# A change to a kernel

A Trainium2 kernel in raw Bass. Each change is traced through the code before it is run; then its result is given, and at the end why.

## The inputs

From the reference program:

~~~python
D_MODEL = 1024
BATCH = 1
SEQ = 256
DEPTH = 2
CHUNK = 64
Q_BLOCK = 128
ROPE_THETA = 500000.0
NORM_EPS = 1e-6
N_MIXERS = 2
DA_HEADS = 8
DA_HEAD_DIM = D_MODEL // (2 * DA_HEADS)
DA_ROT = DA_HEAD_DIM // 4
MLA_HEADS = 16
MLA_Q_RANK = 384
MLA_KV_RANK = 256
MLA_NOPE = 64
MLA_ROPE = 32
MLA_V = 64
FFN_HIDDEN = 2816
CONV_WIDTH = 3
N_DA_LAYERS = (DEPTH + N_MIXERS - 1) // N_MIXERS
N_MLA_LAYERS = DEPTH // N_MIXERS
N_CONV_LAYERS = (DEPTH + N_MIXERS - 1) // N_MIXERS
N_ATTN_LAYERS = DEPTH // N_MIXERS
N_HEADS = 16
N_KV_HEADS = 4
HEAD_DIM = D_MODEL // N_HEADS
GROUP = N_HEADS // N_KV_HEADS
WINDOW = 128
BLOCK = 128
NEG_INF = -1e30
N_BUCKETS = 32
MAX_DISTANCE = 128
PEER_HEADS = 8
N_KEYS = 128
N_EXPERTS = N_KEYS * N_KEYS
PEER_TOPK = 16
QUERY_DIM = 256
SUB_DIM = QUERY_DIM // 2
PEER_CHUNK = 128
RMS_EPS = 1e-6
_drawn_inputs = setup_inputs
def setup_inputs(seed=0):
    out = dict(first_inputs(seed))
    for name, value in second_inputs(seed + 1).items():
        if name != "x":
            out[name + "_2"] = value
    return out
def setup_inputs(seed=0):
    import zlib
    import numpy as np
    out = dict(_drawn_inputs(seed))
    spreads = {}
    factors = {'attn_norm_g': 2.85,
     'ffn_norm_g': 4.421,
     'da_subln_g': 4.836,
     'mla_q_norm_g': 8.0,
     'mla_kv_norm_g': 8.0,
     'ffn_conv_b': 4.578,
     'final_norm_g': 4.127,
     'attn_norm_g_2': 8.0,
     'attn_sink_2': 8.0,
     'rel_bias_2': 8.0,
     'ffn_norm_g_2': 8.0,
     'peer_w_q_2': 3.814,
     'peer_subkeys_2': 3.816,
     'peer_u_2': 4.225,
     'peer_v_2': 3.794,
     'final_norm_g_2': 2.879}
    for name, (base, spread) in spreads.items():
        noise = np.random.default_rng([zlib.crc32(name.encode()), seed]).standard_normal(out[name].shape)
        drawn = base * np.exp(spread * noise) if base else spread * noise
        out[name] = __import__('jax').numpy.asarray(drawn.astype(out[name].dtype))
    for name, factor in factors.items():
        out[name] = (out[name] * factor).astype(out[name].dtype)
    return out
~~~

## The kernel

This version passes the check below. Parts that the changes do not touch are left out, as marked.

~~~python
from contextlib import ExitStack
import numpy as np
import concourse.bass as bass
from concourse import mybir
ALU = mybir.AluOpType
ACT = mybir.ActivationFunctionType
AX = mybir.AxisListType
F32 = mybir.dt.float32
F32R = mybir.dt.float32r
U32 = mybir.dt.uint32
P = 128
T = 256
# ... lines 13 to 80 left out
LEAD = 34
# ... lines 82 to 85 left out
def program(nc, I, consts, hot, laid_columns, laid_rows, out):
    plan = {}
    at = [0, 0]
    def linear(name, blocks, groups):
        plan[name] = (at[0], at[1])
# ... lines 91 to 97 left out
    linear("mla_in", 6, 2)
# ... lines 99 to 109 left out
    linear("gqa_qkv", 12, 3)
# ... lines 111 to 119 left out
    for b in range(2):
        sizes[plan["mla_in"][0] + 4 + b] = 4 * 160
# ... lines 122 to 129 left out
    def v_block(layer, i):
        B = plan[f"peer{layer}"][0] + LEAD
        if i < LEAD - 1:
            return B + i
        return B + 2 * i - LEAD + 2 - (1 if i == P - 1 else 0)
    with ExitStack() as ctx:
# ... lines 136 to 157 left out
        Ah = sb("Ah", [P, 2, T], F32R)
        Al = sb("Al", [P, 2, T], F32R)
# ... lines 160 to 164 left out
        gl = sb("gl", [P, 2, T])
        kept = sb("kept", [P, KEPT - IN_X - 16, T])
        Af = kept[:, 0:2, :]
# ... lines 168 to 191 left out
        def lead_row(layer, j):
# ... lines 193 to 199 left out
            return gl[:, j % 2, :]
        sems = {}
        def S(name):
            if name not in sems:
                sems[name] = ctx.enter_context(nc.semaphore(name))
            return sems[name]
        raw_in = [S(f"raw_in{i}") for i in range(RING)]
        hi_made, lo_made, split_used = S("hi_made"), S("lo_made"), S("split_used")
# ... lines 208 to 252 left out
        da.S, da.PT = view(12288, 16, 384), view(18432, 4, 384)
# ... lines 254 to 270 left out
        mla.S, mla.PT = view(17728, 16, 384), view(23872, 8, 384)
# ... lines 272 to 289 left out
        gqa.S, gqa.PT = view(7168, 16, 512), view(23552, 4, 512)
# ... lines 291 to 330 left out
        G = view(0, P, T)
# ... lines 332 to 338 left out
        for name, kcs in (("n0", 8), ("oda", 8), ("n1", 8), ("n2", 8), ("mcq", 3), ("mck", 2), ("omla", 8), ("n3", 8),
# ... lines 340 to 343 left out
        for i, (name, adds, j) in enumerate((("n0", 0, 0), ("n1", 4, 0), ("n2", 8, 1), ("n3", 12, 1), ("f0", 16, 2), ("n4", 20, 2),
                                             ("n5", 24, 3), ("n6", 28, 4), ("n7", 32, 4), ("f1", 36, 5))):
            norms[name] = (i, adds, j)
        halves = {name: 2 * n for n, name in enumerate(("n1", "n2", "n3", "n5", "n6", "n7", "f1"))}
        BEHIND = ("n0", "n2", "n6")
# ... lines 349 to 351 left out
        tcopies = {"da_qkv": 0, "mla_in": 6, "mla_uq": 8, "mla_ukv": 11, "gqa_qkv": 15}
# ... lines 353 to 360 left out
        def _(pe):
# ... lines 362 to 400 left out
            def rows_group(B, G0, per, ncol, k0=0, ex=0, behind=None):
                pair = 2 * (G0 % 2)
                kc, last = k0, k0 + sum(per) - 1
                for b, m in enumerate(per):
# ... lines 405 to 413 left out
                    i.then_inc(split_used, 1)
# ... lines 415 to 417 left out
            def cols_group(B, G0, ex=0):
                pair = 2 * (G0 % 2)
                for b in range(4):
# ... lines 421 to 427 left out
                    i.then_inc(split_used, 1)
                fresh[0] = None
            def paired_group(B, G0, ex=0):
                pair = 2 * (G0 % 2)
                for b in range(4):
# ... lines 433 to 440 left out
                    i.then_inc(split_used, 1)
                fresh[0] = None
            def wide(name, ah, al, kcs, within={}):
# ... lines 444 to 463 left out
                for kc in range(kcs - 2):
# ... lines 465 to 469 left out
                    i.then_inc(split_used, 1)
                if name in ("down0", "down1"):
                    pe.wait_ge(S("act_lo"), 11 * (int(name[-1]) + 1))
                for t in range(TT):
                    for h in range(2):
                        for kc in (kcs - 2, kcs - 1):
# ... lines 476 to 479 left out
                            if t and h:
                                i.then_inc(split_used, 1)
# ... lines 482 to 520 left out
            def attention(a, groups):
# ... lines 522 to 571 left out
                    for t in range(TT):
                        i = pe.matmul(PS[:, b, t * T:(t + 1) * T], anti,
                                      gqkv[:, t, (GQA_H + GQA_KV) * GQA_DH:(GQA_H + 2 * GQA_KV) * GQA_DH], start=True, stop=True)
                    i.then_inc(aux_full, 1)
                def pairs(s):
                    for j in new_pairs(a, s) if s < a.nsub else ():
                        pair(j)
                def step(s, paired=False):
                    if not paired:
                        pairs(s)
                    if s < a.nsub:
                        scores(s)
                    if 0 <= s - 5 < a.nsub:
                        turn_weights(s - 5)
                    if s == 7:
                        for g in groups:
                            acc_ready(g)
                        if a is gqa:
                            pe.wait_ge(S("v_turned"), 1)
                        if a is da:
                            pe.wait_ge(S("copied_act"), 6)
                            pe.wait_ge(S("copied_dve"), 6)
                    if s >= 7:
                        values(s - 7)
                    elif paired:
                        pairs(s + 1)
                    if a is not da and s >= a.nsub + 5:
                        turn_heads(a, (0,) if s == a.nsub + 5 else (1, 2), bank)
                def rest(first, paired=False):
                    for s in range(first, a.nsub + 7):
                        step(s, paired and s == first)
                    ao = S(f"{nm}_o_read")
                    acc_free[groups[-1]] = acc_free[groups[-1] - 1] = [(ao, 2 * DA_H if a is da else 4)]
                    bank_free[4] = [(ao, 2 * DA_H if a is da else 5)]
                return step, rest, pairs, turn_v
            def peer(layer):
                B, G0 = plan[f"peer{layer}"]
                a0 = layer * P
                h_summed, a_made = S("h_summed"), S("a_made")
                h0 = (P - LEAD) * layer - LEAD
                def hidden(i, ex=0, exa=0):
                    n = u_block(layer, i)
                    pe.wait_ge(lo_made, made(n) + ex)
                    if i >= LEAD + 2:
                        pe.wait_ge(h_summed, h0 + i - 1 + exa)
                    elif layer:
                        pe.wait_ge(h_summed, P - LEAD)
                    s = n % RING
                    both = PS[:, 6 + i % 2, :].rearrange("p (c t) -> p c t", c=2)
                    for k in range(KD):
                        if i == LEAD and k % 2 == 0:
                            pe.wait_ge(S("x_low"), 4 * layer + k // 2 + 1)
                        pe.matmul(both, hi[:, s, k * P:(k + 1) * P], xx[:, :, k, :], start=k == 0, stop=False)
                    for k in range(KD):
                        m = pe.matmul(both[:, 0, :], lo[:, s, k * P:(k + 1) * P], xh[:, k, :], start=False, stop=k == KD - 1)
                    m.then_inc(split_used, 1)
                def values(i, ex=0, exa=0):
                    n = v_block(layer, i)
                    pe.wait_ge(lo_made, made(n) + ex)
                    pe.wait_ge(a_made, a0 + i + 1 + exa)
                    s = n % RING
                    for t in range(TT):
                        for h in range(2):
                            ts = slice(t * P, (t + 1) * P)
                            w = slice(h * 512, (h + 1) * 512)
                            m = mm3(PS[:, 2 * ((G0 + h) % 2) + t, :], Ah[:, i % 2, ts], Al[:, i % 2, ts],
                                    hi[:, s, w], lo[:, s, w], i == 0, i == P - 1)
                            if i == P - 1 and not (t and h):
                                m.then_inc(part_summed, 1)
                    m.then_inc(split_used, 1)
                pe.wait_ge(S("lead_gelu"), LEAD * (layer + 1) - 1)
                for i in range(4):
                    values(i)
                for b in range(4, 8):
                    for s, v in bank_free[b]:
                        pe.wait_ge(s, v)
                with pe.Fori(0, (LEAD - 6) // 4, 1) as it:
                    for i in range(4, 8):
                        values(i, it * 4, it * 4)
                values(LEAD - 2)
                for i in (LEAD, LEAD + 1):
                    hidden(i)
                    values(i - 1)
                with pe.Fori(0, (P - LEAD - 2) // 4, 1) as it:
                    for i in range(LEAD + 2, LEAD + 6):
                        hidden(i, it * 8, it * 4)
                        values(i - 1, it * 8, it * 4)
                values(P - 1)
                for h in range(2):
                    acc_free[G0 + h] = [(x_new, xadds[f"peer{layer}"] + 3 + h)]
            def routing(layer):
                wq = f"wq{layer}"
                B, G0 = plan[wq]
                ra, rd = S("rq_act"), S("rq_dve")
                def scores(j):
                    pe.wait_ge(ra, 4 * layer + j + 1)
                    pe.wait_ge(rd, 4 * layer + j + 1)
# ... lines 669 to 684 left out
                def lead(j):
# ... lines 686 to 703 left out
                    m.then_inc(split_used, 1)
# ... lines 705 to 798 left out
            norm("n2")
            rows_linear("mla_in", [([2] * 4, 512, 0), ([4, 4], 160, 0)])
# ... lines 801 to 824 left out
            for layer in range(2):
                if layer:
                    norm("n6")
                    B, G1 = plan["gqa_qkv"]
                    G0 = plan["gqa_wo"][1]
                    step, rest, pairs, turn_v = attention(gqa, (G0, G0 + 1))
                    for g in range(3):
# ... lines 832 to 834 left out
                        acc_free[G1 + g] = [(s, tcopies["gqa_qkv"] + g + 1) for s in tcopy]
# ... lines 836 to 846 left out
        def _(act):
            cp = nc.scalar
            def split(B, size=BLK, ex=0):
                s = B % RING
                act.wait_ge(raw_in[s], landed[B] + 4 * ex)
                if B >= RING:
                    act.wait_ge(split_used, B - RING + 1 + ex)
                cp.activation(hi[:, s, 0:size], raw[:, s, 0:size], ACT.Copy).then_inc(hi_made, 1)
            nxt = [0]
            def splits_to(B):
                while nxt[0] < B:
                    split(nxt[0], sizes.get(nxt[0], BLK))
                    nxt[0] += 1
            def turned(name, gain, first=0, ks=None):
                base, kcs = xt[name]
                for k in range(kcs) if ks is None else ks:
                    if k % 2 == 0:
                        act.wait_ge(aux_full, aux_at[(name, k // 2)])
                        b = aux_bank[(name, k // 2)]
                    sc = 1.0 if gain is None else (pT[:, gain + k:gain + k + 1] if isinstance(gain, int) else gain)
                    cp.activation(xh[:, first + k, :], PS[:, b, (k % 2) * T:(k % 2 + 1) * T], ACT.Copy,
                                  scale=sc).then_inc(xt_hi, 1)
            def norm(name, gain=None):
                i, adds, j = norms[name]
                def scale(t):
                    act.wait_ge(S("rstd_made"), 2 * i + t + 1)
                    cp.activation(XS[:, t, 512:D], X[:, t, 512:D], ACT.Copy, scale=rstd[:, t:t + 1]).then_inc(xs_made, 1)
                def root(t):
                    act.wait_ge(S("half_summed"), halves[name] + t + 1)
                    act.wait_ge(sq_made, 4 * i + 2 * t + 2)
                    cp.activation(ss[:, 6 + t:7 + t], ss[:, 2 * t + 1:2 * t + 2], ACT.Sqrt, bias=eps_half[:, t:t + 1]).then_inc(rt_made, 1)
                whole = name not in ("f0", "f1") + BEHIND
                if not adds:
                    act.wait_ge(S("set_up"), 1)
                cp.activation(small[:, 58:59], ss[:, 4:5], ACT.Sqrt)
                for q, (t, w) in enumerate(quarters):
                    if adds:
                        act.wait_ge(x_new, adds - 3 + q)
                    elif q % 2 == 0:
                        act.wait_ge(S(f"x_in{t}"), 16)
                    cp.activation(XS[:, t, w], X[:, t, w], ACT.Square, scale=0.5 * D ** -0.5,
                                  accum_out=ss[:, q:q + 1]).then_inc(sq_made, 1)
                    if q == (2 if name in ("n6", "f1") else 1):
                        root(0)
                    if q == 2 and whole:
# ... lines 892 to 897 stand in the diff
                if whole:
                    scale(1)
                if gain is not None:
                    turned(name, gain)
            def two_norms(gain):
                i = norms["f0"][0]
                def root_both(t):
                    act.wait_ge(ms_made, 2 * i + 2 * t + 2)
                    cp.activation(rt2[:, t:t + 1], ms2[:, t:t + 1], ACT.Sqrt).then_inc(rt_made, 1)
                def scale(t):
                    act.wait_ge(S("rstd_made"), 2 * i + t + 1)
                    cp.activation(XS[:, t, 512:D], XS[:, t, 512:D], ACT.Copy, scale=rs2[:, t:t + 1]).then_inc(xs_made, 1)
                cp.activation(small[:, 58:59], ss[:, 4:5], ACT.Sqrt)
                for q, (t, w) in enumerate(quarters):
                    act.wait_ge(x_new, norms["f0"][1] - 3 + q)
                    cp.activation(junk[:, t, w], X[:, t, w], ACT.Square, scale=0.5 * D ** -0.5,
                                  accum_out=ss[:, q:q + 1]).then_inc(sq_made, 1)
                    act.wait_ge(S("y_made"), q + 1)
                    cp.activation(junk2[:, t, w], XS[:, t, w], ACT.Square, scale=0.5 * D ** -0.5,
                                  accum_out=sy[:, q:q + 1]).then_inc(sq_made, 1)
                    if q == 1:
                        root_both(0)
                scale(0)
                root_both(1)
                scale(1)
                turned("n4", gain)
                for t in range(TT):
                    cp.activation(ss[:, 6 + t:7 + t], ss[:, 4 + t:5 + t], ACT.Sqrt).then_inc(rt_made, 1)
            def rows_copy(name, g, G0, size, dst, bank_ex=0, ex=0):
                cp.copy(dst(0), PS[:, 2 * (G0 % 2), 0:size]).then_inc(S("copied_act"), 1)
            def attention(a):
                nm = a.name
                w_all = P * len(a.blocks)
                def soft(s):
# ... lines 932 to 1002 left out
            def after(B):
                act.wait_ge(split_used, B)
# ... lines 1005 to 1028 left out
            def qkv_copy(g, it=0):
                ex = it * 2
                act.wait_ge(split_used, B + 4 * g + 4 + ex * 4)
# ... lines 1032 to 1060 left out
            def ffn(layer, nm, gain):
# ... lines 1062 to 1065 left out
                def conv_a(g, it=0):
                    act.wait_ge(split_used, B + 4 * g + 4 + it * 8)
# ... lines 1068 to 1104 left out
            norm("n2", G_ATTN + KD)
            def rows_linear(name, groups, dst, after=(), normed=None):
# ... lines 1107 to 1113 left out
                def copy(g):
                    act.wait_ge(split_used, ends[g])
# ... lines 1116 to 1129 left out
            copies = tcopies["mla_in"]
# ... lines 1131 to 1141 left out
            rows_linear("mla_in", [([2] * 4, 512, 0), ([4, 4], 160, 0)],
                        lambda t, g: proj[:, t, 0:512] if g == 0 else proj[:, t, 512:672], {0: q_part}, "n2")
# ... lines 1144 to 1152 left out
            for g in range(4):
                act.wait_ge(split_used, B + g + 1)
# ... lines 1155 to 1163 left out
            for g in range(6):
                if g < 5:
                    splits_to(B + 4 * g + 8)
                if g < 2:
                    act.wait_ge(split_used, B + 4 * g + 4)
# ... lines 1169 to 1182 left out
            def routing(layer):
# ... lines 1184 to 1192 left out
                for g in range(4):
                    if g < 3:
                        splits_to(B + 4 * g + 8)
                    act.wait_ge(split_used, B + 4 * g + 4)
# ... lines 1197 to 1201 left out
                def lead(j):
                    act.wait_ge(split_used, u_block(layer, j) + 1)
# ... lines 1204 to 1218 left out
                def batch(b):
                    act.wait_ge(aux_full, n0 + b + 1)
                    src = PS[:, 4 + (n0 + b) % 4, :].rearrange("p (t i) -> p t i", t=4)
                    dst = G[:, :, 4 * b:4 * b + 4].rearrange("p i t -> p t i")
# ... lines 1223 to 1241 left out
            def peer(layer, lead):
                B, _ = plan[f"peer{layer}"]
                a0 = layer * P
                M = B + LEAD
                h0 = LEAD * layer
                def gelu(i, exa=0):
                    act.wait_ge(S("h_summed"), (P - LEAD) * layer + i - LEAD + 1 + exa)
                    cp.activation(gl[:, i % 2, :], gl[:, i % 2, :], ACT.Gelu).then_inc(S("gelu_made"), 1)
                def lead_high(i, ex=0):
                    act.wait_ge(S("lead_weighed"), h0 + i + 1 + ex)
                    if i >= 2:
                        act.wait_ge(split_used, v_block(layer, i - 2) + 1 + ex)
                    g = G[:, bass.ds(i + ex, 1), :].rearrange("p a b -> p (a b)")
                    cp.activation(Ah[:, i % 2, :], g, ACT.Copy).then_inc(S("lead_high"), 1)
# ... lines 1256 to 1285 left out
            B, G0 = plan["gqa_qkv"]
            def group_copy(g):
                act.wait_ge(split_used, B + 4 * g + 4)
# ... lines 1289 to 1311 left out
        def _(dve):
# ... lines 1313 to 1324 left out
            def split(B, size=BLK, ex=0):
                s = B % RING
                dve.wait_ge(hi_made, made(B) + ex)
                V.tensor_tensor(lo[:, s, 0:size], raw[:, s, 0:size], hi[:, s, 0:size].bitcast(F32),
                                ALU.subtract).then_inc(lo_made, 1)
# ... lines 1330 to 1338 left out
            def exp_small(x, n, ni, r, p):
                link(V.tensor_scalar(x, x, -87.0, 88.0, ALU.max, ALU.min))
                link(V.tensor_scalar(n, x, 1.0 / float(np.log(2.0)), 12582912.0, ALU.mult, ALU.add))
                link(V.tensor_scalar(n, n, 12582912.0, None, ALU.subtract))
# ... lines 1343 to 1356 left out
            def splits_to(B):
                while nxt[0] < B:
                    split(nxt[0], sizes.get(nxt[0], BLK))
                    nxt[0] += 1
            def turned(name, gain, first=0, ks=None):
                base, kcs = xt[name]
                for k in range(kcs) if ks is None else ks:
# ... lines 1364 to 1367 left out
                    if gain is None:
                        i = V.tensor_tensor(xl[:, first + k, :], src, xhk, ALU.subtract)
                    else:
                        g = pT[:, gain + k:gain + k + 1] if isinstance(gain, int) else gain
                        i = V.scalar_tensor_tensor(xl[:, first + k, :], src, g, xhk, ALU.mult, ALU.subtract)
# ... lines 1373 to 1381 left out
                    V.tensor_scalar(ss[:, 4 + t:5 + t], ss[:, 2 * t:2 * t + 1], ss[:, 2 * t + 1:2 * t + 2], EPS / 4, ALU.add,
                                    ALU.add).then_inc(ms_made, 1)
            def half_sum(name, t):
                dve.wait_ge(sq_made, 4 * norms[name][0] + 2 * t + 1)
                V.tensor_scalar(eps_half[:, t:t + 1], ss[:, 2 * t:2 * t + 1], EPS / 4, None, ALU.add).then_inc(S("half_summed"), 1)
            def root(name, t):
                i, adds, j = norms[name]
                dve.wait_ge(ms_made, 2 * i + t + 1)
                dve.wait_ge(rt_made, 2 * i + t + 1)
                rsqrt_one(ss[:, 4 + t:5 + t], ss[:, 6 + t:7 + t], rstd[:, t:t + 1], rstd[:, 2 + t:3 + t]).then_inc(S("rstd_made"), 1)
            def scaled(name, t):
                i, adds, j = norms[name]
                dve.wait_ge(S("rstd_made"), 2 * i + t + 1)
                if name == "f1":
                    dve.wait_ge(S("gain_in"), 32)
                    for w in ((slice(0, 512), slice(512, D)) if t else (slice(0, D),)):
                        V.scalar_tensor_tensor(XS[:, t, w], X[:, t, w], rstd[:, t:t + 1], fing[:, w], ALU.mult,
                                               ALU.mult).then_inc(S("final_made"), 1)
                else:
                    V.tensor_scalar(XS[:, t, 0:512], X[:, t, 0:512], rstd[:, t:t + 1], None, ALU.mult).then_inc(xs_made, 1)
            def add_x(name, B_end, then, gain):
                _, G0 = plan[name]
                if "peer" in name:
                    dve.wait_ge(S("x_back"), 16 * (int(name[-1]) + 1))
                for q, (t, w) in enumerate(quarters):
                    if q < 3:
                        dve.wait_ge(part_summed, 3 * list(xadds).index(name) + q + 1)
                    else:
                        mean(then, 0)
                        if "peer" not in name:
                            root(then, 0)
                        dve.wait_ge(split_used, B_end)
                    V.tensor_tensor(X[:, t, w], X[:, t, w], PS[:, 2 * ((G0 + q % 2) % 2) + t, :], ALU.add).then_inc(x_new, 1)
                    if q % 2:
# ... lines 1416 to 1421 stand in the diff
                    root(then, 1)
                    return
                if "peer" in name:
                    root(then, 0)
                scaled(then, 0)
                mean(then, 1)
                root(then, 1)
                scaled(then, 1)
                if gain is not None:
                    turned(then, gain)
            def two_norms(gain):
                i, adds, _ = norms["f0"]
                _, G0 = plan["down1"]
                def add(q):
                    t, w = quarters[q]
                    if q < 3:
                        dve.wait_ge(part_summed, 3 * list(xadds).index("down1") + q + 1)
                    else:
                        dve.wait_ge(split_used, plan["down1"][0] + FT)
                    V.tensor_tensor(X[:, t, w], X[:, t, w], PS[:, 2 * ((G0 + q % 2) % 2) + t, :], ALU.add).then_inc(x_new, 1)
                    dve.wait_ge(x_new, adds - 3 + q)
                    V.tensor_tensor(XS[:, t, w], X[:, t, w], fing[:, w], ALU.mult).then_inc(S("y_made"), 1)
                def means(t):
                    dve.wait_ge(sq_made, 4 * i + 4 * t + 3)
                    V.tensor_scalar(ss[:, 4 + t:5 + t], ss[:, 2 * t:2 * t + 1], ss[:, 2 * t + 1:2 * t + 2], EPS / 4, ALU.add,
                                    ALU.add).then_inc(ms_made, 1)
                    dve.wait_ge(ms_made, 2 * i + 2 * t + 1)
                    link(V.tensor_scalar(tmp2[:, t:t + 1], ss[:, 4 + t:5 + t], EPS, sy[:, 2 * t:2 * t + 1], ALU.mult, ALU.add))
                    dve.wait_ge(sq_made, 4 * i + 4 * t + 4)
                    V.tensor_tensor(ms2[:, t:t + 1], tmp2[:, t:t + 1], sy[:, 2 * t + 1:2 * t + 2], ALU.add).then_inc(ms_made, 1)
                def root_both(t):
                    dve.wait_ge(rt_made, 2 * i + t + 1)
                    rsqrt_one(ms2[:, t:t + 1], rt2[:, t:t + 1], rs2[:, t:t + 1], tmp2[:, t:t + 1]).then_inc(S("rstd_made"), 1)
                def scale(t):
# ... lines 1456 to 1485 left out
            def rope(x1, x2, cos, sin, t1, t2, o1=None, o2=None):
# ... lines 1487 to 1489 left out
                last([V.tensor_tensor(o1, o1, t2, ALU.subtract), V.tensor_tensor(o2, o2, t1, ALU.add)])
# ... lines 1491 to 1625 left out
            def qkv_copy(g, it=0):
                dve.wait_ge(split_used, B + 4 * g + 4 + it * 8)
# ... lines 1628 to 1636 left out
            def parameters():
# ... lines 1638 to 1645 left out
                link(V.tensor_tensor(neg_lam, lam_sum[:, 1:2], lam_sum[:, 0:1], ALU.subtract))
# ... lines 1647 to 1689 left out
            def ffn(layer):
# ... lines 1691 to 1714 left out
                def lo_out(g, it=0):
                    dve.wait_ge(S("act_hi"), base + g + 1 + it * 2)
                    V.tensor_tensor(actL[:, bass.ds(2 * g + it * 4, 2), :].rearrange("p a b -> p (a b)"), prod[:, g % 2, :],
                                    actH[:, bass.ds(2 * g + it * 4, 2), :].rearrange("p a b -> p (a b)").bitcast(F32),
                                    ALU.subtract).then_inc(S("act_lo"), 1)
# ... lines 1720 to 1746 left out
                wide(f"down{layer}", 22, *(("f0", G_CONV2) if layer else ("n2", G_ATTN + KD)))
            ffn(0)
            def rows_linear(name, groups, dst, after=(), normed=None):
# ... lines 1750 to 1757 left out
                for g in range(len(groups)):
                    if g + 1 < len(groups):
                        one(g + 1)
                    dve.wait_ge(split_used, ends[g])
# ... lines 1762 to 1778 left out
            def q_part():
                dve.wait_ge(S("copied_act"), tcopies["mla_in"] + 1)
                scaled_part(0, 0, MLA_QR)
                splits_to(plan["mla_uq"][0] + 1)
            rows_linear("mla_in", [([2] * 4, 512, 0), ([4, 4], 160, 0)],
                        lambda t, g: proj[:, t, 0:512] if g == 0 else proj[:, t, 512:672], {0: q_part}, "n2")
# ... lines 1785 to 1788 left out
            dve.wait_ge(S("copied_act"), tcopies["mla_in"] + 2)
# ... lines 1790 to 1811 left out
            for g in range(4):
                dve.wait_ge(split_used, B + g + 1)
# ... lines 1814 to 1828 left out
            for g in range(6):
# ... lines 1830 to 1836 left out
                if g in (2, 3):
                    dve.wait_ge(S("mix_read"), 2)
                    dve.wait_ge(split_used, B + 4 * g + 4)
# ... lines 1840 to 1849 left out
                if g >= 4:
                    if g == 5:
                        splits_to(plan["cout"][0] + RING - 1)
                    dve.wait_ge(split_used, B + 4 * g + 4)
# ... lines 1854 to 1860 left out
                    V.tensor_tensor(actL[:, half, :], cvY[:, g - 4], actH[:, half, :].bitcast(F32), ALU.subtract).then_inc(S("mix_lo"), 1)
            wide("cout", 8, "n5", G_FFN2)
            def routing(layer):
# ... lines 1864 to 1881 left out
                for g in range(4):
                    if g < 3:
                        splits_to(B + 4 * g + 8)
                    dve.wait_ge(split_used, B + 4 * g + 4)
# ... lines 1886 to 1904 left out
                V.tensor_tensor(cand2[:, :, :, 0:TOPK], tv, tv[:, :, :, 0:1].to_broadcast([P, TT, PH, TOPK]), ALU.subtract).then_inc(step, 1)
# ... lines 1906 to 1911 left out
                for r, step_p, first in ((ra, TOPK, 0), (rb, CUT, WHOLE * TOPK - WHOLE * CUT)):
                    link(V.tensor_scalar(r, tpf, 1.0 / step_p, -first / step_p - (step_p - 1) / (2.0 * step_p), ALU.mult, ALU.add))
                    link(V.tensor_scalar(r, r, whole, None, ALU.add))
                    link(V.tensor_scalar(r, r, whole, None, ALU.subtract))
# ... lines 1916 to 1919 left out
                V.tensor_tensor(rb, tpf, rows_end[:, 0], ALU.subtract).then_inc(S("places_made"), 1)
# ... lines 1921 to 1958 left out
                              .to_broadcast([P, 5, P]))
                    V.tensor_tensor(first, iota5, chosen, ALU.is_equal).then_inc(hot, 1)
                    for k in range(3):
                        t = 4 * b + k + 4 * ex
                        V.tensor_scalar(oh[:, b % HOTS, 1, (k + 1) * P:(k + 2) * P], iota, selT[:, 0, bass.ds(t, 1)],
                                        selT[:, 2, bass.ds(t, 1)], ALU.is_equal, ALU.mult).then_inc(hot, 1)
                for b in range(HOTS):
                    batch(b)
                with dve.Fori(0, 64 // HOTS - 1, 1) as it:
                    for b in range(HOTS, 2 * HOTS):
                        batch(b, it * HOTS)
            def peer(layer):
                B, _ = plan[f"peer{layer}"]
                M = B + LEAD
                dve.wait_ge(S("dense_read"), 64 * (layer + 1))
                def weigh_lead(i):
                    dve.wait_ge(S("lead_gelu"), LEAD * layer + i + 1)
                    V.tensor_tensor(G[:, i, :], G[:, i, :], lead_row(layer, i), ALU.mult).then_inc(S("lead_weighed"), 1)
                def x_low(n):
                    w = slice(2 * n, 2 * n + 2)
                    V.tensor_tensor(xl[:, w, :], xw[:, w, :], xh[:, w, :].bitcast(F32),
                                    ALU.subtract).then_inc(S("x_low"), 1)
                for i in range(8):
                    weigh_lead(i)
                split(M)
                for p in (1, 2):
                    for i in range(4 * p + 4, 4 * p + 8):
                        weigh_lead(i)
                    split(M + p)
                for p in range(3, LEAD - 13):
                    weigh_lead(p + 13)
                    split(M + p)
                for n in range(4):
                    x_low(n)
                    split(M + LEAD - 13 + n)
                def add_parts(i, ex=0):
                    dve.wait_ge(split_used, u_block(layer, i) + 1 + 2 * ex)
                    dve.wait_ge(S("a_made"), P * layer + i - 1 + ex)
                    V.tensor_reduce(gl[:, i % 2, :], PS[:, 6 + i % 2, :].rearrange("p (c t) -> p t c", c=2), AX.X,
                                    ALU.add).then_inc(S("h_summed"), 1)
                for p in range(LEAD - 9, LEAD + 3):
                    split(M + p)
                p0 = LEAD + 3
                with dve.Fori(0, (P - LEAD - 2) // 2, 1) as it:
                    for x in range(2):
                        add_parts(LEAD + x, it * 2)
                        split(M + p0 + 2 * x, BLK, it * 4)
                        split(M + p0 + 2 * x + 1, BLK, it * 4)
# ... lines 2007 to 2012 stand in the diff
                add_x(f"peer{layer}", B + 2 * P, *(("f1", None) if layer else ("n6", G_ATTN2)))
            routing(0)
            peer(0)
            clear_keys(gqa)
            B, G0 = plan["gqa_qkv"]
            copies = tcopies["gqa_qkv"]
            rows = S("gqa_rows_ready")
            def group_copy(g):
                dve.wait_ge(split_used, B + 4 * g + 4)
                dve.wait_ge(S("rstd_made"), 2 * norms["n6"][0] + 2)
                V.tensor_scalar(gqkv[:, 1, qkv_cols[g]:qkv_cols[g] + 512], PS[:, 2 * ((G0 + g) % 2) + 1, :], rstd[:, 1:2], None,
                                ALU.mult).then_inc(S("copied_dve"), 1)
            def both_copied(g):
                dve.wait_ge(S("copied_act"), copies + g + 1)
                dve.wait_ge(S("copied_dve"), copies + g + 1)
            one, rest = attention(gqa)
            splits_to(B + 8)
            group_copy(0)
            both_copied(0)
            last([V.tensor_copy(kdup[:, t], gqkv[:, t, D:D + GQA_KV * GQA_DH].rearrange("p (g d) -> p g d", d=GQA_DH)
                                .unsqueeze(2).to_broadcast([P, GQA_KV, 2, GQA_DH])) for t in range(TT)])
            V.tensor_copy(small[:, 5:6], neg_lam).then_inc(rows, 1)
            splits_to(B + 12)
            group_copy(1)
            both_copied(1)
            V.tensor_copy(small[:, 5:6], neg_lam).then_inc(rows, 1)
            for s in range(3):
                one(s)
            group_copy(2)
            both_copied(2)
            V.tensor_copy(small[:, 5:6], neg_lam).then_inc(rows, 1)
            rest(3)
            wide("gqa_wo", 8, "n7", G_FFN2 + KD)
            routing(1)
            peer(1)
        @block.gpsimd
        def _(pool):
# ... lines 2050 to 2065 left out
            for layer in range(2):
                if layer:
                    attention(gqa)
                a0 = layer * P
                pool.wait_ge(split_used, plan[f"wq{layer}"][0] + 16)
                for n in range(4):
                    w = slice(2 * n, 2 * n + 2)
                    nc.gpsimd.tensor_tensor(xw[:, w, :], xl[:, w, :].bitcast(F32), xh[:, w, :].bitcast(F32),
                                            ALU.add).then_inc(S("x_whole"), 1)
                pool.wait_ge(S("places_made"), layer + 1)
                st = seltmp[1]
                for m in range(DVE_KEYS, TOPK):
                    nc.gpsimd.tensor_scalar(st[:, :, :, m], tijf[:, 1].rearrange("p t h k -> p (t h) k"), float(m), None,
                                            ALU.is_equal).then_inc(S("keys_compared"), 1)
                pool.wait_ge(S("keys_compared"), (TOPK - DVE_KEYS) * (layer + 1))
                keys = sif.rearrange("p t (h c) k -> p (t h) c k", c=2)[:, :, 1, DVE_KEYS:]
                nc.gpsimd.tensor_tensor(st[:, :, :, DVE_KEYS:], st[:, :, :, DVE_KEYS:],
                                        keys.unsqueeze(2).to_broadcast([P, TT * PH, TOPK, TOPK - DVE_KEYS]),
                                        ALU.mult).then_inc(S("keys_picked"), 1)
                def lead_low(i, ex=0):
                    pool.wait_ge(S("lead_high"), LEAD * layer + i + 1 + ex)
                    if i >= 2:
                        pool.wait_ge(split_used, v_block(layer, i - 2) + 1 + ex)
                    g = G[:, bass.ds(i + ex, 1), :].rearrange("p a b -> p (a b)")
                    nc.gpsimd.tensor_tensor(Al[:, i % 2, :], g, Ah[:, i % 2, :].bitcast(F32), ALU.subtract).then_inc(S("a_made"), 1)
                def weigh(i, ex=0):
                    pool.wait_ge(S("gelu_made"), (P - LEAD) * layer + i - LEAD + 1 + ex)
                    pool.wait_ge(split_used, v_block(layer, i - 2) + 1 + 2 * ex)
                    s = i % 2
                    g = G[:, bass.ds(i + ex, 1), :].rearrange("p a b -> p (a b)")
                    nc.gpsimd.tensor_tensor(Af[:, s, :], gl[:, s, :], g, ALU.mult).then_inc(S("a_raw"), 1)
                    nc.gpsimd.tensor_tensor(Ah[:, s, :], gl[:, s, :], g, ALU.mult).then_inc(S("a_raw"), 1)
                    pool.wait_ge(S("a_raw"), 2 * ((P - LEAD) * layer + i - LEAD) + 2 + 2 * ex)
                    nc.gpsimd.tensor_tensor(Al[:, s, :], Af[:, s, :], Ah[:, s, :].bitcast(F32), ALU.subtract).then_inc(S("a_made"), 1)
                lead_low(0)
                lead_low(1)
                with pool.Fori(0, (LEAD - 2) // 2, 1) as it:
                    for i in (2, 3):
                        lead_low(i, it * 2)
                weigh(LEAD)
# ... lines 2106 to 2112 stand in the diff
                sp.dma_start(X[:, t, :], I["x"][0][t * P:(t + 1) * P, :]).then_inc(S(f"x_in{t}"), 16)
                if t == 0:
                    sp.dma_start(con[:, 0:P], consts[:, 0:P]).then_inc(S("ident_in"), 16)
            sp.dma_start(pT[:, 0:KD], laid_columns[:, 0:KD]).then_inc(S("first_gain_in"), 16)
            def load(dst, src):
                sp.dma_start(dst, src).then_inc(params_in, 16)
            def parameters():
                sp.dma_start(pT[:, KD:], laid_columns[:, KD:]).then_inc(S("columns_in"), 16)
                load(con[:, P:], consts[:, P:])
                load(lamv, laid_rows[:, 0:4 * DA_DH].rearrange("o (k d) -> o k d", d=DA_DH).to_broadcast([P, 4, DA_DH]))
                load(sinks, laid_rows[:, 4 * DA_DH:].to_broadcast([P, GQA_H]))
                load(subg, I["da_subln_g"].rearrange("l (p o) -> p (l o)", o=1))
                load(hotv[0:BUCKETS + 1, :], hot[:, 0:512])
                load(relv[0:BUCKETS, :], I["rel_bias_2"])
                load(relv[BUCKETS:BUCKETS + 1, :], hot[BUCKETS:BUCKETS + 1, 512:])
            def block_in(B, src, ex=0, shape=None):
                s = B % RING
                if B >= RING:
                    if B - RING in leads:
                        sp.wait_ge(split_used, B - RING + 1)
                    else:
                        sp.wait_ge(lo_made, made(B - RING) + ex)
                n = 1
                for d in src.shape[1:]:
                    n *= d
                dst = raw[:, s, 0:n]
                if len(src.shape) == 3:
                    dst = dst.rearrange("p (a b) -> p a b", a=src.shape[1])
                elif len(src.shape) == 4:
                    dst = dst.rearrange("p (a b c) -> p a b c", a=src.shape[1], b=src.shape[2])
                sp.dma_start(dst, src).then_inc(raw_in[s], 16)
            def tiles(w):
                return w.rearrange("(k p) n -> p k n", p=P)
            def wide(name, w, kcs):
# ... lines 2147 to 2149 left out
            def ffn(layer):
# ... lines 2151 to 2153 left out
                def group(it):
                    for b in range(4):
                        s = (B + b) % RING
                        sp.wait_ge(lo_made, made(B + b - RING) + it * 4)
# ... lines 2158 to 2160 left out
                        sp.dma_start(dst, src).then_inc(raw_in[s], 16)
                with sp.Fori(0, 11, 1) as it:
# ... lines 2163 to 2177 left out
            B = plan["mla_in"][0]
# ... lines 2179 to 2193 left out
            sp.wait_ge(split_used, plan["up1"][0] + 44)
            sp.dma_start(fing, I["final_norm_g"].unsqueeze(0).to_broadcast([P, D])).then_inc(S("gain_in"), 16)
            even("cin", I["conv_w_in_2"][0], 6, (2, 3, 4, 5, 0, 1))
            wide("cout", I["conv_w_out_2"][0], KD)
            def peer(layer):
                B = plan[f"peer{layer}"][0]
                u, v = I["peer_u_2"][layer], I["peer_v_2"][layer]
                def u_in(i, ex=0, exb=0):
                    block_in(u_block(layer, i), u[bass.ds(i * P + ex * P, P), :], exb)
                def v_in(i, ex=0, exb=0):
                    block_in(v_block(layer, i), v[bass.ds(i * P + ex * P, P), :], exb)
                for i in range(LEAD):
                    u_in(i)
                    if i == 0:
                        sp.wait_ge(xs_made, 4 * norms["n7" if layer else "n5"][2] + 4)
                        sp.dma_start(aside, X[:, :, :]).then_inc(S("x_aside"), 16)
                for i in range(4):
                    v_in(i)
                with sp.Fori(0, (LEAD - 6) // 4, 1) as it:
                    for i in range(4, 8):
                        v_in(i, it * 4, it * 4)
                v_in(LEAD - 2)
                sp.wait_ge(S("lead_weighed"), LEAD * layer + KEPT)
                sp.wait_ge(S("x_aside"), 16 * (layer + 1))
                sp.dma_start(X[:, :, :], aside).then_inc(S("x_back"), 16)
                with sp.Fori(0, (P - LEAD) // 2, 1) as it:
                    for i in (LEAD, LEAD + 1):
                        u_in(i, it * 2, it * 4)
                        v_in(i - 1, it * 2, it * 4)
                v_in(P - 1)
            even("wq0", I["peer_w_q_2"][0], 4)
            peer(0)
            even("gqa_qkv", I["attn_w_qkv_2"][0], 3, (2, 0, 1))
            sp.wait_ge(split_used, plan["gqa_qkv"][0] + 4)
            sp.wait_ge(S("table_out"), 16)
            for n in range(1, 4):
                bias_heads(sp, n)
            wide("gqa_wo", I["attn_w_o_2"][0], KD)
            even("wq1", I["peer_w_q_2"][1], 4)
            peer(1)
            sp.wait_ge(S("a_made"), 2 * P)
            sp.dma_start(fing, I["final_norm_g_2"].unsqueeze(0).to_broadcast([P, D])).then_inc(S("gain_in"), 16)
            sp.wait_ge(S("gain_in"), 32)
_INS = ["x", "attn_norm_g", "ffn_norm_g", "da_w_qkv", "da_lam_q1", "da_lam_k1", "da_lam_q2", "da_lam_k2",
        "da_subln_g", "da_w_o", "mla_w_in", "mla_q_norm_g", "mla_kv_norm_g", "mla_w_uq", "mla_w_ukv", "mla_w_o",
        "ffn_w_up", "ffn_conv_w", "ffn_conv_b", "ffn_w_down", "final_norm_g", "conv_norm_g_2", "conv_w_in_2",
        "conv_w_2", "conv_w_out_2", "attn_norm_g_2", "attn_w_qkv_2", "attn_sink_2", "attn_w_o_2", "rel_bias_2",
        "ffn_norm_g_2", "peer_w_q_2", "peer_subkeys_2", "peer_u_2", "peer_v_2", "final_norm_g_2"]
_COLUMNS = ["attn_norm_g", "ffn_norm_g", "mla_q_norm_g", "mla_kv_norm_g", "conv_norm_g_2", "attn_norm_g_2", "ffn_norm_g_2",
            "conv_w_2", "ffn_conv_w", "ffn_conv_b"]
_ROWS = ["da_lam_q1", "da_lam_q2", "da_lam_k1", "da_lam_k2", "attn_sink_2"]
def kernel(**inputs):
    import concourse.bacc as bacc
    from concourse.bass_utils import run_bass_kernel_spmd
    nc = bacc.Bacc("TRN2", target_bir_lowering=False, num_devices=1, dynamic_dma_scratch_size=1024)
    arrays, I = {}, {}
    for name in _INS:
        if name in _COLUMNS or name in _ROWS:
            continue
        a = np.asarray(inputs[name])
        if name == "peer_u_2":
            a = a.reshape(2, P, P, KD, P).transpose(0, 1, 4, 3, 2).reshape(2, P * P, D)
        if name == "peer_subkeys_2":
            a = a.reshape(2, 2 * PH, P, P).transpose(0, 3, 1, 2)
        a = np.ascontiguousarray(a)
        arrays["in_" + name] = a
        I[name] = nc.dram_tensor("in_" + name, a.shape, mybir.dt.from_np(a.dtype), kind="ExternalInput").ap()
    columns = [np.asarray(inputs[name]).reshape(-1, P) for name in _COLUMNS[:-2]]
    for l in range(2):
        columns += [np.asarray(inputs[name])[l].reshape(-1, P) for name in _COLUMNS[-2:]]
    rows = [np.asarray(inputs[name]).reshape(1, -1) for name in _ROWS]
    laid = []
    for name, a in (("laid_columns", np.concatenate(columns).T), ("laid_rows", np.concatenate(rows, axis=1))):
        arrays[name] = np.ascontiguousarray(a)
        laid.append(nc.dram_tensor(name, a.shape, F32, kind="ExternalInput").ap())
    packed, hot = shape_constants()
    arrays["shape_constants"], arrays["bucket_rows"] = packed, hot
    c = nc.dram_tensor("shape_constants", packed.shape, F32, kind="ExternalInput").ap()
# ... lines 2272 to 2276 left out
~~~

## The check

Each version is built for the chip and then run in the instruction-level simulator with its race detector on. The run must end, and the outputs must be finite and agree with the reference within bounds. A version can fail by a data race, a semaphore race, a deadlock, NaN or inf, wrong values, a read of memory that it has not written, or a refusal by the build. The simulator fills memory that was never written with NaN and refuses most reads of bytes that still belong to an earlier tile.

## Change 1, to the kernel above

~~~diff
--- before.py
+++ after.py
@@ -892,6 +892,7 @@
                         scale(0)
                 if name in BEHIND:
                     turned(name, gain)
+                    splits_to(plan["mla_in" if name == "n2" else "gqa_qkv"][0] + 4)
                     root(1)
                     return
                 root(1)
@@ -1416,6 +1417,7 @@
                         half_sum(then, t)
                 if then in BEHIND:
                     turned(then, gain)
+                    splits_to(B_end + 4)
                     mean(then, 1)
                     if "peer" in name:
                         root(then, 0)
@@ -2007,6 +2009,15 @@
                 add_parts(P - 2)
                 split(B + 2 * P - 1)
                 add_parts(P - 1)
+                last_row = (P - LEAD) * (layer + 1)
+                s = (P - 1) % 2
+                dve.wait_ge(S("gelu_made"), last_row)
+                dve.wait_ge(split_used, v_block(layer, P - 3) + 1)
+                dve.wait_ge(S("a_raw"), 2 * last_row - 2)
+                V.tensor_tensor(Af[:, s, :], gl[:, s, :], G[:, P - 1, :], ALU.mult).then_inc(S("a_raw"), 1)
+                V.tensor_tensor(Ah[:, s, :], gl[:, s, :], G[:, P - 1, :], ALU.mult).then_inc(S("a_raw"), 1)
+                dve.wait_ge(S("a_raw"), 2 * last_row)
+                V.tensor_tensor(Al[:, s, :], Af[:, s, :], Ah[:, s, :].bitcast(F32), ALU.subtract).then_inc(S("a_made"), 1)
                 nxt[0] = B + 2 * P
                 if layer == 0:
                     splits_to(B + 2 * P + 2)
@@ -2106,7 +2117,6 @@
                 with pool.Fori(0, (P - LEAD - 2) // 2, 1) as it:
                     for i in (LEAD + 1, LEAD + 2):
                         weigh(i, it * 2)
-                weigh(P - 1)
         @block.sync
         def _(sp):
             for t in range(TT):
~~~

### Trace

1. Hunks in order.
   - ACT `norm`: for names in BEHIND, two more blocks are split before `root(1)` (`raw`, `hi`; `hi_made`).
   - DVE `add_x`: `splits_to(B_end + 4)` before `mean(then, 1)` (`lo`; `lo_made`).
   - DVE `peer`: row P-1 = 127 is weighed there, touching `gl`, `G`, `Af`, `Ah`, `Al` slot 1, `a_raw` and `a_made`.
   - Pool: `weigh(P - 1)` is removed, along with its waits on `gelu_made`, `split_used` and `a_raw`.

2. Does "n0", also in BEHIND, make ACT split up to `gqa_qkv` at the very start? That would hang. However, this `norm` calls `root(0)` at q == 1, which reads `halves[name]`, and `halves` has no "n0". The passing code could not build such a call, so n0 takes another route. Only n2 and n6 reach the new line.

3. n2: ACT splits the first four mla_in blocks, the last two of them after `turned`. The 640-wide blocks are +4 and +5, so both sides use full size here. The ACT waits are `raw_in` and an older `split_used`; the final quarter of down0 has already been summed for X. On DVE, `B_end` for down0 is taken as its end, and mla_in follows. `half_sum` is issued before `turned`, so ACT's `root(1)` still gets its input. ACT makes `hi_made` before DVE needs it, without needing `mean(then, 1)`. No cycle shows.

4. n6: `B_end + 4` is B + 2P + 4 and DVE's `nxt[0]` is at least B + 2P, so two more blocks follow the two already split. ACT goes to gqa_qkv + 4. ACT's `nxt` in peer is left out. `root(1)` comes after, and nothing in those splits needs `rstd_made`.

5. Operands of row 127: `V.tensor_tensor` on SBUF, `gl[:, 1, :]` and `G[:, 127, :]` both [P, T], `Ah`/`Al` F32R as Pool wrote them. All are full-partition tiles, so the start quadrants agree. `G` was produced earlier and is only read here.

6. `a_raw`, layer 0: Pool does rows 34 to 126, 93 rows, 186 increments. `last_row` = 94, so DVE waits for 186, adds two and waits for 188. Pool's own wait for row 126 is 2*92+2 = 186, reached by Pool's increments alone since DVE adds only after 186. Layer 1 row 34 waits for 190; its increments follow a gelu that follows later DVE sums, so 188 came first. This semaphore is ordered.

7. Slot reuse: `Ah` and `Al` slot 1 were last read by `values(125)`. DVE waits for `split_used` at v_block(125)+1 = B+253, which closes that. Pool's read of `Af` slot 1 for row 125 raised `a_made` to 126, which `values(125)` waited for, so `Af` is safe too. `gl` slot 1 is covered by `gelu_made` at 94.

8. `a_made`, layer 0: leads give 34, Pool rows 34..126 give 93, total 127; DVE's row 127 gives 128. PE's `values(126)` waits for `a0 + 127`. Can DVE's increment arrive before Pool's for row 126?
   - DVE waited for `a_raw` 186, meaning both Pool multiplies of row 126 are complete. Pool's `Al` subtract of row 126 comes after that same count and is waited for by nobody on DVE.
   - `add_parts(127)` waits for `a_made` at P - 1 - 1... with i = 127, `P * layer + i - 1` = 126, which is row 125.
   - The `split_used` wait covers `values(125)`, which needs 126. `hidden(127)` is issued before `values(126)`, so finishing it proves nothing about row 126.
   - `gelu_made` 94 depends on `h_summed`, hence on DVE and PE only as far as `hidden(127)`.

9. So with `a_made` at 126, two unordered increments remain: Pool's row 126 and DVE's row 127. Either can bring 127 and release `values(126)`, which reads `Al[:, 0]`, perhaps still being written by Pool. Before the change both increments came from Pool in row order. The Trainium skill's architecture page says engines run in parallel and synchronise only through semaphores, and none orders this pair. Layer 1 repeats it at 255.

10. Count check for later users: sync's wait for 2 * P = 256 needs both layers' full totals, so it still means all rows.

11. Ranking: steps 2 to 4 give no hang. The ambiguous `a_made` wait in the first peer layer is structural, whatever the timing; the overlap on `Al` is its possible consequence. The forecast is a semaphore race at `values(126)`.

Verdict before the run: it fails with a semaphore race (chance of passing: 7 in 100).

### Result

The version failed with a semaphore race.

~~~text
SemaphoreRace: DVE (I-13874) increments semaphore 158:a_made from 127 to 128 and is not ordered after PE (I-5830)'s wait for it >= 127, which can be met by Pool (I-15360) (incremented it to 127) and also by this update: on hardware the wait may pass after either.
~~~

## Trying a fix

Steps 8 and 9 found it: PE's wait for `a_made` >= 127 is the one in `values(126)`, Pool's row 126 brings 127, and DVE's row 127 brings 128. DVE must wait for Pool's count in either layer before its own increment.

~~~diff
--- before.py
+++ after.py
@@ -2018,4 +2018,5 @@
                 V.tensor_tensor(Ah[:, s, :], gl[:, s, :], G[:, P - 1, :], ALU.mult).then_inc(S("a_raw"), 1)
                 dve.wait_ge(S("a_raw"), 2 * last_row)
+                dve.wait_ge(S("a_made"), P * (layer + 1) - 1)
                 V.tensor_tensor(Al[:, s, :], Af[:, s, :], Ah[:, s, :].bitcast(F32), ALU.subtract).then_inc(S("a_made"), 1)
                 nxt[0] = B + 2 * P
~~~

DVE now increments `a_made` only after Pool has brought it to 127, or 255 in layer 1, so its update is ordered after every increment that the wait of `values(126)` counts. Pool's row 126 needs only gelu 93 and the release by `values(124)`, neither of which depends on the new DVE step, so no cycle appears. The `a_raw` totals stay right. The remaining risk is in the early splits, whose surroundings are partly left out. Chance of passing: 88 in 100.

The patched version passed the check.

The run confirms that the one added wait removes the reported race and hides no second fault in the simulator; the patched version was not run on a chip. It cures the fault in both layers. It gives up the overlap of DVE's row 127 subtract with Pool's row 126 subtract. The forecast's "needs only gelu 93" holds for layer 0 (187 in layer 1) and omits Pool's own `a_raw` wait, which is for 186 in layer 0 and 374 in layer 1 and is met by Pool's own multiplies of row 126.

## Why change 1 failed

An increment that a wait did not count is safe when it is ordered after that wait, or after the increments that the wait counted. The message applies this rule. Before the change Pool raised the counter for every row, in row order.

On a chip `values(126)` could read `Al[:, 0, :]` before Pool finishes it; the DVE has three instructions to finish against Pool's one, which probably makes that rare, but no wait forbids it (not run).

The trace in hindsight. The forecast was right. Steps 8 and 9 decided it: the first separated Pool's multiplies from its subtract, and the second named the wait that the message names. The counts of steps 6 and 7 recompute: `a_raw` 186 and 188, layer 1 row 34 at 190, and `v_block` of row 125 plus one giving B + 253.

Step 2 on n0 and step 4 on ACT's `nxt` touched left-out lines. The early splits stay in the patched version, which settles that they neither hang nor race in the simulator. The trace named no second fault, and none showed.

To carry over. When the last item of a loop moves to another engine but keeps the shared counter, check that the new engine's increment is ordered after the old engine's final increment of that same semaphore, or after the wait that counts that increment. Being ordered after an earlier stage of the old engine's last item is not enough.
